# A change to a kernel

A Trainium2 kernel in Tile for eight cores. Each change is traced through the code before it is run; then its result is given, and at the end why.

## The inputs

From the reference program:

~~~python
D_MODEL = 2048
BATCH = 1
SEQ = 128
DEPTH = 2
DEC_BATCH = 1
DEC_SEQ = 512
PAST_LEN = 128
GRID_W = 64
N_HEADS = 16
N_KV_HEADS = 4
HEAD_DIM = 128
GROUP = N_HEADS // N_KV_HEADS
BRANCH = N_HEADS * HEAD_DIM
KV_W = N_KV_HEADS * HEAD_DIM
PROJ_W = 2 * BRANCH + 2 * KV_W
N_MIXERS = 2
N_WINDOW_LAYERS = (DEPTH + 1) // 2
WINDOW = 128
Q_BLOCK = 128
ROPE_THETA = 10000.0
EPS = 1e-6
NEG_INF = -1e30
kernel_name = "hybrid_dit_prefix_window_axial_gqa_step"
_drawn_inputs = setup_float32
def setup_float32(seed: int = 0) -> dict:
    key = jax.random.key(0)
    ks = jax.random.split(key, 14)
    f32 = jnp.float32
    cache_shape = (DEC_BATCH, DEPTH, PAST_LEN, N_KV_HEADS, HEAD_DIM)
    return {
        "x_prompt": jax.random.normal(ks[0], (BATCH, SEQ, D_MODEL), f32),
        "x_sample": jax.random.normal(ks[1], (DEC_BATCH, DEC_SEQ, D_MODEL), f32),
        "c": jax.random.normal(ks[2], (DEC_BATCH, D_MODEL), f32),
        "cache_k": jax.random.normal(ks[3], cache_shape, f32),
        "cache_v": jax.random.normal(ks[4], cache_shape, f32),
        "c_ctx": jax.random.normal(ks[5], (D_MODEL,), f32),
        "norm_g": 1.0 + 0.02 * jax.random.normal(ks[6], (DEPTH, D_MODEL), f32),
        "w_mod": 0.5 * D_MODEL ** -0.5 * jax.random.normal(ks[7], (DEPTH, D_MODEL, 3 * D_MODEL), f32),
        "b_mod": 0.02 * jax.random.normal(ks[8], (DEPTH, 3 * D_MODEL), f32),
        "w_in": D_MODEL ** -0.5 * jax.random.normal(ks[9], (DEPTH, D_MODEL, PROJ_W), f32),
        "q_norm_g": 1.0 + 0.02 * jax.random.normal(ks[10], (DEPTH, HEAD_DIM), f32),
        "k_norm_g": 1.0 + 0.02 * jax.random.normal(ks[11], (DEPTH, HEAD_DIM), f32),
        "sinks": jax.random.normal(ks[12], (N_WINDOW_LAYERS, N_HEADS), f32),
        "w_out": BRANCH ** -0.5 * jax.random.normal(ks[13], (DEPTH, BRANCH, D_MODEL), f32),
    }
def setup_float32(seed=0):
    import zlib
    import numpy as np
    out = dict(_drawn_inputs(seed))
    spreads = {}
    factors = {'cache_k': 5.351,
     'cache_v': 4.281,
     'norm_g': 2.9,
     'q_norm_g': 8.0,
     'k_norm_g': 2.82,
     'sinks': 8.0}
    for name, (base, spread) in spreads.items():
        noise = np.random.default_rng([zlib.crc32(name.encode()), seed]).standard_normal(out[name].shape)
        drawn = base * np.exp(spread * noise) if base else spread * noise
        out[name] = __import__('jax').numpy.asarray(drawn.astype(out[name].dtype))
    for name, factor in factors.items():
        out[name] = (out[name] * factor).astype(out[name].dtype)
    return out
def setup_inputs():
    return {k: jnp.asarray(v).astype(jnp.bfloat16) for k, v in setup_float32(0).items()}
~~~

## The kernel

This version passes the check below. Lines that stand in the diff are not repeated here, as marked.

~~~python
import math
import numpy as np
import ml_dtypes
from concourse import mybir
import concourse.bass as bass
AF = mybir.ActivationFunctionType
ALU = mybir.AluOpType
AX = mybir.AxisListType
BF = mybir.dt.bfloat16
F32 = mybir.dt.float32
HF = mybir.dt.float16
P = 128
NC8 = 8
KT = 16
NCH = 5
EPS = 1e-6
NEG = -1e30
def input_shard_spec():
    r8 = ("core_a", "core_b", "hbm")
    r4 = ("core_a", "core_b")
    return {
        "x_prompt": (None, None, r8),
        "x_sample": (None, None, r8),
        "norm_g": (None, r8),
        "sinks": (None, r8),
        "cache_k": (None, None, None, r4, None),
        "cache_v": (None, None, None, r4, None),
        "w_out": (None, None, r8),
    }
def _consts():
# ... lines 31 to 40 stand in the diff
    nxt = np.where(i[None, :] <= i[:, None], 0.0, NEG)
    m = np.concatenate([ident, prev, nxt], axis=1)
    return np.ascontiguousarray(t.astype(np.float32)), np.ascontiguousarray(m.astype(ml_dtypes.bfloat16))
def kernel(tc, ins, outs):
    nc = tc.nc
    pid = nc.sync.partition_id()
    cs_np, m_np = _consts()
    cs_d = nc.inline_tensor(cs_np, name="rope_tab")
    m_d = nc.inline_tensor(m_np, name="mask_tab")
    def after(ins_, *deps):
        for d in deps:
            tc.add_manual_dep(
                ins_.ins, d.ins.name,
                mybir.DependencyInfo(mybir.DependencyClass.Sync, mybir.DependencyReason.DATA),
                reason="load pacing",
            )
    with (
        tc.sbuf_pool(name="const", bufs=1) as cp,
        tc.sbuf_pool(name="wt", bufs=1) as wp,
        tc.sbuf_pool(name="xch", bufs=1) as xp,
        tc.sbuf_pool(name="act", bufs=1) as ap_,
        tc.sbuf_pool(name="wk", bufs=2) as wk,
        tc.psum_pool(name="ps", bufs=1) as pp,
    ):
        h_all = [xp.tile([P, NC8, 2 * P], HF, name=f"hT_{c}") for c in range(NCH)]
        y_all = [xp.tile([P, NC8, 2 * P], HF, name=f"yT_{c}") for c in range(NCH)]
        hT = [h_all, h_all]
        yT = [y_all, y_all]
        ssq0_all = xp.tile([NC8, NCH * P], F32, name="ssq0_all")
        ssq1_all = [xp.tile([NC8, P], F32, name=f"ssq1_all{c}") for c in range(NCH)]
        kv_all = [xp.tile([P, NC8, 2 * P], BF, name=f"kv_all{l}") for l in range(2)]
        shared = [t[:] for t in h_all + y_all + ssq1_all + kv_all] + [ssq0_all[:]]
# ... lines 73 to 79 stand in the diff
                s = cc.sems[sem_i[0]]
                sem_i[0] += 1
                inc = cc.remote_dma_broadcast_einops(dst, src, remote_sem=s, repeat=pattern)
                cc.wait_inc(s, inc, acquire=[dst])
            xtok = ap_.tile([P, NCH, 256], BF, name="xtok")
            nc.sync.dma_start(out=xtok[:, 0, :], in_=ins["x_prompt"][0])
# ... lines 86 to 96 stand in the diff
                    in_=ins["b_mod"][l].rearrange("(w r) -> w r", w=3)[:, bass.ds(pid * 256, 256)].rearrange(
# ... lines 98 to 163 stand in the diff
            nc.vector.memset(eps2[:, 1:2], 128.0 * EPS)
            nc.vector.memset(eps2[:, 2:3], 1.0)
            idh = cp.tile([P, P], HF, name="idh")
            nc.vector.tensor_copy(idh[:], ident)
            ones_b = cp.tile([P, P], BF, name="ones_b")
            nc.vector.memset(ones_b[:], 1.0)
            ones_f = cp.tile([NC8, P], F32, name="ones_f")
            nc.vector.memset(ones_f[:], 1.0)
            def ps(tag="pj", dt=HF):
                if tag == "pj":
                    return pp.tile([P, 512], F32, name="pj", bufs=2)
                if tag == "S":
                    return pp.tile([P, 1024], F32, name="S", bufs=2)
                if tag == "pt":
                    return pp.tile([P, 1024], dt, name="pt", bufs=1)
                if tag == "o":
                    return pp.tile([P, 512], F32, name="o", bufs=1)
            pt = ps("pt", BF)
            nc.tensor.transpose(pt[:, 0:48], rows[:], ident[0:48, 0:48])
            vec = cp.tile([P, 48], F32, name="vec")
            nc.vector.tensor_copy(vec[:], pt[:, 0:48])
            th_c = cp.tile([P, 32], F32, name="th_c")
            nc.vector.tensor_scalar(th_c[:], vec[:, 0:32], -80.0, None, op0=ALU.max)
            nc.scalar.activation(th_c[:], th_c[:], AF.Exp, scale=-1.0)
            nc.scalar.activation(th_c[:], th_c[:], AF.Ln, bias=eps2[:, 2:3])
            nc.scalar.activation(th_c[:], th_c[:], AF.Exp, scale=-1.0)
            sc = cp.tile([P, KT, 2], HF, name="sc")
            nc.vector.tensor_tensor(
                sc[:].rearrange("p k s -> p s k"), th_c[:].rearrange("p (s k) -> p s k", s=2),
                vec[:, 0:32].rearrange("p (s k) -> p s k", s=2), op=ALU.mult
            )
            x0T = ap_.tile([P, 2, NCH * P], BF, name="x0T")
            for g in range(0, 10, 5):
                pt = ps("pt", BF)
                for j in range(5):
                    nc.tensor.transpose(pt[:, j * P : (j + 1) * P], xtok[:, j, (g // 5) * P : (g // 5 + 1) * P], ident)
                nc.vector.tensor_copy(x0T[:, g // 5, :], pt[:, 0 : 5 * P])
            sq0 = ap_.tile([P, 2, NCH * P], BF, name="sq0")
            for h in range(2):
                nc.scalar.activation(sq0[:, h, :], x0T[:, h, :], AF.Square)
            row0 = cp.tile([1, NCH * P], F32, name="row0")
            for a, b in ((0, 512), (512, 640)):
                pr = ps()
                for h in range(2):
                    nc.tensor.matmul(pr[0:1, 0 : b - a], ones_b[:, 0:1], sq0[:, h, a:b], start=h == 0, stop=h == 1)
# ... lines 209 to 219 stand in the diff
                        )
                n = 2 * len(whichs)
                m = cp.tile([P, n, 2], F32, name=f"mod{l}_{whichs[0]}")
                b0 = 36 + 6 * l + 2 * whichs[0]
                nc.vector.tensor_tensor(
                    m[:], pm[:, 0 : 2 * n].rearrange("p (i s) -> p i s", s=2),
# ... lines 226 to 233 stand in the diff
                    nc.vector.tensor_scalar(a[:, h, :], m[:, 2 + h, :], 1.0, gv, op0=ALU.add, op1=ALU.mult)
                nc.vector.tensor_scalar(a[:], a[:], math.sqrt(2048.0), None, op0=ALU.mult)
                modv[l] = (a, m)
            def mod_gate(l):
                m = mod_gemv(l, (2,))
                return m
            def rs_from(pss, n, name):
                rs = wk.tile([P, n], F32, name=name, bufs=2 if n == P else 1)
                nc.scalar.activation(rs[:], pss, AF.Ln, bias=eps2[:, 0:1])
                nc.scalar.activation(rs[:], rs[:], AF.Exp, scale=-0.5)
                return rs
            def h_own(l, c, xT, rs):
                a, m = modv[l]
                s = 1 if c == 0 else 0
                ho = wk.tile([P, 2, P], HF, name="ho", bufs=3)
# ... lines 249 to 287 stand in the diff
                st["qT"] = [ap_.tile([P, 2, P], HF, name=f"qT{c}") for c in range(NCH)]
                st["sz"] = [ap_.tile([P, 2, P], BF, name=f"sz{c}") for c in range(NCH)]
                st["r3"] = [ap_.tile([P, 4], F32, name=f"r3_{c}") for c in range(NCH)]
                st["nr"] = [ap_.tile([P, 2], F32, name=f"nr_{c}") for c in range(NCH)]
                kT, v = st["kT"], st["v"]
                pt = ps("pt", BF)
                nc.tensor.transpose(pt[:, 0:P], kctx[:, l, :], ident)
                nc.vector.tensor_copy(kT[:, 5, :], pt[:, 0:P])
                last = {}
                def qkv(c):
                    pj = ps()
                    st["pj", c] = pj
                    for k in range(KT):
                        last["qkv", c] = nc.tensor.matmul(
                            pj[:], hT[l][c][:, k // 2, (k % 2) * P : (k % 2 + 1) * P], wq[l][:, k, :],
                            start=k == 0, stop=k == KT - 1,
                        )
                    r3 = st["r3"][c]
                    ss = wk.tile([P, 4], F32, name="ss", bufs=2)
                    junk = wk.tile([P, P], BF, name="junk", bufs=2)
                    for i in range(3):
                        nc.scalar.activation(junk[:], pj[:, i * P : (i + 1) * P], AF.Square, accum_out=ss[:, i : i + 1])
# ... lines 310 to 315 stand in the diff
                        nc.vector.tensor_tensor(
                            qk[:, 0:2, :], pj[:, 0:256].rearrange("p (h d) -> p h d", h=2), g3[:, 0:2, :], op=ALU.mult
                        )
                        nc.vector.scalar_tensor_tensor(
# ... lines 320 to 332 stand in the diff
                        pv = pj[:, 0:384].rearrange("p (h x f) -> p h x f", h=6, x=2)
                        tv = tb[:, b].rearrange("p h (a x f) -> p (h a) x f", a=2, x=2)
                        mv = m2[:].rearrange("p h (a x f) -> p (h a) x f", a=2, x=2)
                        for x in range(2):
                            nc.vector.tensor_tensor(mv[:, :, x, :], pv[:, :, 1 - x, :], tv[:, :, x, :], op=ALU.mult)
                        nc.vector.tensor_tensor(m1[:, 2, :], m1[:, 2, :], m2[:, 2, :], op=ALU.add)
                        nc.scalar.activation(qk[:, 2, :], m1[:, 2, :], AF.Copy, scale=r3[:, 2:3])
                        nc.vector.tensor_tensor(qk[:, 0:2, :], m1[:, 0:2, :], m2[:, 0:2, :], op=ALU.add)
                    nc.vector.tensor_scalar(st["nr"][c][:], r3[:, 0:2], -1.0, None, op0=ALU.mult)
                def kvout():
                    bcast(kv_all[l][:], st["kvo"][:].rearrange("p a b -> p (a b)"), "R p f -> S p R f")
                    for i in range(2):
                        nc.sync.dma_start(
                            out=outs[2 + i][0, l],
                            in_=kv_all[l][:].rearrange("p (j two) f -> p j two f", two=2)[:, :, 0, i * P : (i + 1) * P],
                        )
                def tr(c):
                    qk = st["qk", c]
                    pt = ps("pt")
                    for i in range(3):
                        nc.tensor.transpose(pt[:, i * P : (i + 1) * P], qk[:, i, :], idh[:])
                    nc.vector.tensor_copy(st["qT"][c][:].rearrange("p h t -> p (h t)"), pt[:, 0:256])
                    nc.vector.tensor_copy(kT[:, c, :], pt[:, 256:384])
                def zproj(c):
                    pj = ps()
                    for h in range(2):
                        for k in range(KT):
                            last["z", c] = nc.tensor.matmul(
                                pj[:, h * P : (h + 1) * P], wz[l][:, k, h * P : (h + 1) * P],
# ... lines 362 to 375 stand in the diff
                    if l == 0:
                        lo, hi = max(1, c - 1), min(4, c + 1)
                        masks = {}
                        if c - 1 >= 1:
                            masks[c - 1] = mprev
                        if c + 1 <= 4:
                            masks[c + 1] = mnext
                        return list(range(lo, hi + 1)) + [5], masks
                    return [1, 2, 3, 4, 5], {}
                def smax(c, h):
                    slots, masks = keys(c)
                    n = len(slots) * P
                    S = ps("S")
                    q = st["qT"][c][:, h, :]
                    j = 0
                    while j < len(slots):
                        s0 = slots[j]
                        if s0 in masks:
                            nc.tensor.matmul(S[:, j * P : (j + 1) * P], q, kT[:, s0, :], start=True, stop=False)
                            nc.tensor.matmul(S[:, j * P : (j + 1) * P], ident, masks[s0], start=False, stop=True)
                            j += 1
                            continue
                        e = j
                        while e < len(slots) and slots[e] == s0 + (e - j) and slots[e] not in masks and (e // 4) == (j // 4):
                            e += 1
                        nc.tensor.matmul(
                            S[:, j * P : e * P], q, kT[:, s0 : s0 + e - j, :].rearrange("p a b -> p (a b)"),
                            start=True, stop=True,
                        )
                        j = e
                    rm = wk.tile([P, 4], F32, name="rm", bufs=6)
                    nc.vector.reduce_max(rm[:, 0:1], S[:, 0:n], axis=AX.X)
                    if l == 0:
                        nc.vector.tensor_scalar(
                            rm[:, 1:2], rm[:, 0:1], st["nr"][c][:, h : h + 1], nsink[:, h : h + 1], op0=ALU.mult, op1=ALU.min
                        )
                    else:
                        nc.vector.tensor_scalar(rm[:, 1:2], rm[:, 0:1], st["nr"][c][:, h : h + 1], None, op0=ALU.mult)
                    Pm = wk.tile([P, 5 * P], HF, name="Pm", bufs=4)
                    nc.scalar.activation(
                        Pm[:, 0:n], S[:, 0:n], AF.Exp, bias=rm[:, 1:2], scale=st["r3"][c][:, h : h + 1], accum_out=rm[:, 2:3]
# ... lines 417 to 426 stand in the diff
                    if h == 0:
                        st["PT", c] = wk.tile([P, 5, 2, P], HF, name="PT", bufs=2)
                    PT, Pm = st["PT", c], st["Pm", c, h]
                    pt = ps("pt")
                    for j in range(len(slots)):
                        nc.tensor.transpose(pt[:, j * P : (j + 1) * P], Pm[:, j * P : (j + 1) * P], idh[:])
                    src = pt[:, 0:n].rearrange("p (j q) -> p j q", q=P)
                    if h == 0:
                        nc.vector.tensor_copy(PT[:, 0 : len(slots), h, :], src)
                    else:
                        nc.scalar.activation(PT[:, 0 : len(slots), h, :], src, AF.Copy)
                def pv(c):
                    slots, _ = keys(c)
                    PT = st["PT", c]
                    o = ps("o")
                    for j, s0 in enumerate(slots):
                        vv = vctx[:, l, :] if s0 == 5 else v[:, s0, :]
                        nc.tensor.matmul(
                            o[:, 0:256], vv, PT[:, j].rearrange("p h q -> p (h q)"), start=j == 0, stop=j == len(slots) - 1
                        )
# ... lines 447 to 472 stand in the diff
            def O0(c):
                s = 1 if c == 0 else 0
                pj = ps()
                for o in range(2):
                    for k in range(KT):
                        o0["last", c] = nc.tensor.matmul(
                            pj[:, o * P : (o + 1) * P], wo[0][:, k, o * P : (o + 1) * P],
                            yT[0][c][:, k // 2, (k % 2) * P : (k % 2 + 1) * P], start=k == 0, stop=k == KT - 1,
                        )
# ... lines 482 to 492 stand in the diff
                sq = o0["sq", c]
                for o in range(2):
                    nc.tensor.matmul(pr[0:1, 0:P], ones_b[:, 0:1], sq[:, o, :], start=o == 0, stop=o == 1)
                row = wk.tile([1, P], F32, name="row1", bufs=2)
                nc.vector.tensor_copy(row[:], pr[0:1, 0:P])
                bcast(ssq1_all[c][:], row[:], "R p f -> S (R p) f")
            def B0(c):
                pr2 = ps("o")
# ... lines 501 to 550 stand in the diff
                for k in range(KT):
                    nc.tensor.matmul(
# ... lines 553 to 570 stand in the diff
~~~

## The check

Each version is built for the chip and then run in the instruction-level simulator with its race detector on. The run must end, and the outputs must be finite and agree with the reference within bounds. A version can fail by a data race, a semaphore race, a deadlock, NaN or inf, wrong values, a read of memory that it has not written, or a refusal by the build. The simulator fills memory that was never written with NaN and refuses most reads of bytes that still belong to an earlier tile. Tile gives a tile its slot at its first write; tiles of one tag take their slots in the order in which the code first writes them, while other ready work may be reordered; a deadlock over slots is found when the kernel is built.

## Change 1, to the kernel above

~~~diff
--- before.py
+++ after.py
@@ -31,10 +31,13 @@
     row = np.repeat(np.arange(8), 64).astype(np.float32)
     col = np.tile(np.arange(64), 8).astype(np.float32)
     inv = (np.float32(10000.0) ** (-np.arange(32, dtype=np.float32) / np.float32(32))).astype(np.float32)
-    ang = np.stack([row[:, None] * inv, col[:, None] * inv], axis=1)
-    cos, sin = np.cos(ang), np.sin(ang)
-    t = np.stack([cos, sin, -sin], axis=0)
-    t = t.reshape(3, 4, P, 64).transpose(2, 0, 1, 3).reshape(P, 3 * 4 * 64)
+    rang, cang = row[:, None] * inv, col[:, None] * inv
+    t = np.zeros((P, 3, 5, 32), np.float32)
+    for b in range(4):
+        t[:, 0, b], t[:, 1, b] = np.cos(rang[b * P : (b + 1) * P]), np.sin(rang[b * P : (b + 1) * P])
+    t[:, 0, 4], t[:, 1, 4] = np.cos(cang[:P]), np.sin(cang[:P])
+    t[:, 2] = -t[:, 1]
+    t = t.reshape(P, 480)
     i = np.arange(P)
     ident = np.eye(P, dtype=np.float32)
     prev = np.where(i[None, :] >= i[:, None], 0.0, NEG)
@@ -73,7 +76,12 @@
         nsem = 1 + 2 * NCH + 2 * NCH + NCH + 2 + NCH
         with (
             tc.collective(replica_groups=[list(range(8))], shared_outs=shared, sems=nsem) as cc,
-            tc.manual_schedule(engines={mybir.EngineType.PE}),
+            tc.manual_schedule(
+                engines={
+                    mybir.EngineType.PE, mybir.EngineType.DVE, mybir.EngineType.Activation,
+                    mybir.EngineType.Pool, mybir.EngineType.SP,
+                }
+            ),
         ):
             sem_i = [0]
             def bcast(dst, src, pattern):
@@ -86,11 +94,48 @@
             nc.sync.dma_start(out=xtok[:, 1:5, :], in_=ins["x_sample"][0].rearrange("(b p) c -> p b c", p=P))
             msk = cp.tile([P, 3 * P], BF, name="msk")
             ident, mprev, mnext = msk[:, 0:P], msk[:, P : 2 * P], msk[:, 2 * P : 3 * P]
-            nc.sync.dma_start(out=msk[:], in_=m_d[:, :])
+            nc.scalar.dma_start(out=msk[:], in_=m_d[:, :])
             rows = cp.tile([48, P], BF, name="rows")
-            nc.sync.dma_start(out=rows[0:16, :], in_=ins["c"][0].rearrange("(k p) -> k p", p=P))
-            nc.sync.dma_start(out=rows[16:32, :], in_=ins["c_ctx"].rearrange("(k p) -> k p", p=P))
-            nc.sync.dma_start(out=rows[32:36, :], in_=ins["norm_g"].rearrange("l (h p) -> (l h) p", p=P))
+            nc.scalar.dma_start(out=rows[0:16, :], in_=ins["c"][0].rearrange("(k p) -> k p", p=P))
+            nc.scalar.dma_start(out=rows[16:32, :], in_=ins["c_ctx"].rearrange("(k p) -> k p", p=P))
+            nc.scalar.dma_start(out=rows[32:36, :], in_=ins["norm_g"].rearrange("l (h p) -> (l h) p", p=P))
+            wm = {}
+            wq = [wp.tile([P, KT, 512], BF, name=f"wq{l}") for l in range(2)]
+            wz, wo = {}, {}
+            hist = []
+            def paced(out, in_, depth=3):
+                d = nc.sync.dma_start(out=out, in_=in_)
+                if len(hist) >= depth:
+                    after(d, hist[-depth])
+                hist.append(d)
+            def load_mod(l, whichs, depth=3):
+                src = ins["w_mod"][l].rearrange("(k p) c -> p k c", p=P)
+                if 2 in whichs:
+                    wm[l, 2] = wp.tile([P, KT, 256], BF, name="wm_g")
+                else:
+                    wm[l, 0] = wp.tile([P, KT, 512], BF, name="wm_s")
+                for w in whichs:
+                    for k in range(0, KT, 4):
+                        dst = wm[l, 2][:, k : k + 4, :] if w == 2 else wm[l, 0][:, k : k + 4, w * 256 : (w + 1) * 256]
+                        paced(dst, src[:, k : k + 4, bass.ds(pid * 256 + w * 2048, 256)], depth)
+            def load_wq(l):
+                src = ins["w_in"][l].rearrange("(k p) c -> p k c", p=P)
+                for k in range(0, KT, 4):
+                    r = slice(k, k + 4)
+                    paced(wq[l][:, r, 0:256], src[:, r, bass.ds(pid * 256, 256)])
+                    paced(wq[l][:, r, 256:384], src[:, r, bass.ds((pid // 2) * 128 + 4096, 128)])
+                    paced(wq[l][:, r, 384:512], src[:, r, bass.ds((pid // 2) * 128 + 4608, 128)])
+            def load_wz(l):
+                src = ins["w_in"][l].rearrange("(k p) c -> p k c", p=P)
+                wz[l] = wp.tile([P, KT, 256], BF, name="wz")
+                for k in range(0, KT, 4):
+                    paced(wz[l][:, k : k + 4, :], src[:, k : k + 4, bass.ds(pid * 256 + 2048, 256)])
+            def load_wo(l):
+                src = ins["w_out"][l].rearrange("(k p) c -> p k c", p=P)
+                wo[l] = wp.tile([P, KT, 256], BF, name="wo")
+                for k in range(0, KT, 4):
+                    paced(wo[l][:, k : k + 4, :], src[:, k : k + 4, :])
+            load_mod(0, (0, 1), depth=6)
             for l in range(2):
                 nc.sync.dma_start(
                     out=rows[36 + 6 * l : 42 + 6 * l, :],
@@ -98,66 +143,22 @@
                         "w (h p) -> w h p", p=P
                     ),
                 )
-            wm = {}
-            wq = [wp.tile([P, KT, 512], BF, name=f"wq{l}") for l in range(2)]
-            wz, wo = {}, {}
-            def load_mod(l, whichs, deps=(), step=8, depth=0):
-                hist = []
-                src = ins["w_mod"][l].rearrange("(k p) c -> p k c", p=P)
-                if 2 in whichs:
-                    wm[l, 2] = wp.tile([P, KT, 256], BF, name="wm_g")
-                else:
-                    wm[l, 0] = wp.tile([P, KT, 512], BF, name="wm_s")
-                for w in whichs:
-                    for k in range(0, KT, step):
-                        if w == 2:
-                            dst = wm[l, 2][:, k : k + step, :]
-                        else:
-                            dst = wm[l, 0][:, k : k + step, w * 256 : (w + 1) * 256]
-                        d = nc.sync.dma_start(out=dst, in_=src[:, k : k + step, bass.ds(pid * 256 + w * 2048, 256)])
-                        after(d, *deps)
-                        if depth and len(hist) >= depth:
-                            after(d, hist[-depth])
-                        hist.append(d)
-            def load_win(l, k, n, deps=(), what="qkvz"):
-                src = ins["w_in"][l].rearrange("(k p) c -> p k c", p=P)
-                r = slice(k, k + n)
-                ds = []
-                if "z" in what and l not in wz:
-                    wz[l] = wp.tile([P, KT, 256], BF, name="wz")
-                if "q" in what:
-                    ds.append(nc.sync.dma_start(out=wq[l][:, r, 0:256], in_=src[:, r, bass.ds(pid * 256, 256)]))
-                if "k" in what:
-                    ds.append(nc.sync.dma_start(out=wq[l][:, r, 256:384], in_=src[:, r, bass.ds((pid // 2) * 128 + 4096, 128)]))
-                    ds.append(nc.sync.dma_start(out=wq[l][:, r, 384:512], in_=src[:, r, bass.ds((pid // 2) * 128 + 4608, 128)]))
-                if "z" in what:
-                    ds.append(nc.sync.dma_start(out=wz[l][:, r, :], in_=src[:, r, bass.ds(pid * 256 + 2048, 256)]))
-                for d in ds:
-                    after(d, *deps)
-            def load_wo(l, deps=()):
-                src = ins["w_out"][l].rearrange("(k p) c -> p k c", p=P)
-                wo[l] = wp.tile([P, KT, 256], BF, name="wo")
-                for k in range(0, KT, 8):
-                    d = nc.sync.dma_start(out=wo[l][:, k : k + 8, :], in_=src[:, k : k + 8, :])
-                    after(d, *deps)
-            load_mod(0, (0, 1), step=4, depth=3)
-            for k in range(0, KT, 8):
-                load_win(0, k, 8, what="z")
-            cst = cp.tile([P, 3, 4, 64], F32, name="cst")
+            load_wz(0)
+            cst = cp.tile([P, 3, 5, 32], F32, name="cst")
             gb = [cp.tile([P, 2, P], BF, name=f"gb{l}") for l in range(2)]
             snk = cp.tile([P, 2], BF, name="snk")
             kctx = cp.tile([P, 2, P], BF, name="kctx")
             vctx = cp.tile([P, 2, P], BF, name="vctx")
-            for k in range(0, KT, 4):
-                load_win(0, k, 4, what="qk")
-            nc.sync.dma_start(out=cst[:], in_=cs_d[:, :].rearrange("p (a b c) -> p a b c", a=3, b=4))
-            for l in range(2):
+            def load_small(l):
                 nc.sync.dma_start(out=gb[l][:, 0, :], in_=ins["q_norm_g"][l : l + 1, :].broadcast_to([P, P]))
                 nc.sync.dma_start(out=gb[l][:, 1, :], in_=ins["k_norm_g"][l : l + 1, :].broadcast_to([P, P]))
-            nc.sync.dma_start(out=snk[:], in_=ins["sinks"][0:1, :].broadcast_to([P, 2]))
-            for l in range(2):
                 nc.sync.dma_start(out=kctx[:, l, :], in_=ins["cache_k"][0, l, :, 0, :])
                 nc.sync.dma_start(out=vctx[:, l, :], in_=ins["cache_v"][0, l, :, 0, :])
+            nc.sync.dma_start(out=cst[:], in_=cs_d[:, :].rearrange("p (a b c) -> p a b c", a=3, b=5))
+            nc.sync.dma_start(out=snk[:], in_=ins["sinks"][0:1, :].broadcast_to([P, 2]))
+            load_small(0)
+            load_wq(0)
+            load_small(1)
             nc.scalar.preload_act_table_set("natural_log_exp_and_others")
             eps2 = cp.tile([P, 3], F32, name="eps2")
             nc.vector.memset(eps2[:, 0:1], 2048.0 * EPS)
@@ -209,11 +210,13 @@
                 nc.vector.tensor_copy(row0[:, a:b], pr[0:1, 0 : b - a])
             bcast(ssq0_all[:], row0[:], "R p f -> S (R p) f")
             modv = {}
-            def mod_gemv(l, whichs):
+            def mod_gemv(l, whichs, mid=None):
                 pm = ps("o")
                 for i, (w, h) in enumerate([(w, h) for w in whichs for h in range(2)]):
                     src = wm[l, 2] if w == 2 else wm[l, 0]
                     off = (0 if w == 2 else w * 256) + h * P
+                    if i == 2 and mid is not None:
+                        mid()
                     for k in range(KT):
                         nc.tensor.matmul(
                             pm[:, 2 * i : 2 * i + 2], src[:, k, off : off + P], sc[:, k, :], start=k == 0, stop=k == KT - 1
@@ -226,8 +229,8 @@
                     vec[:, b0 : b0 + n].unsqueeze(2).broadcast_to([P, n, 2]), op=ALU.add,
                 )
                 return m
-            def mod_ss(l):
-                m = mod_gemv(l, (0, 1))
+            def mod_ss(l, mid=None):
+                m = mod_gemv(l, (0, 1), mid)
                 a = cp.tile([P, 2, 2], F32, name=f"a{l}")
                 for h in range(2):
                     gv = vec[:, 32 + 2 * l + h : 33 + 2 * l + h]
@@ -249,39 +252,62 @@
                 for h in range(2):
                     t = wk.tile([P, P], F32, name="ho_t", bufs=2)
                     nc.vector.scalar_tensor_tensor(t[:], xT[:, h, :], a[:, h, s : s + 1], rs, op0=ALU.mult, op1=ALU.mult)
-                    nc.vector.tensor_scalar(ho[:, h, :], t[:], m[:, h, s : s + 1], None, op0=ALU.add)
+                    nc.scalar.activation(ho[:, h, :], t[:], AF.Identity, bias=m[:, h, s : s + 1])
                 bcast(hT[l][c][:], ho[:].rearrange("p a b -> p (a b)"), "R p f -> S p R f")
-            mod_ss(0)
+            def rsb():
+                for a, b in ((0, 512), (512, 640)):
+                    pr = ps()
+                    nc.tensor.matmul(pr[:, 0 : b - a], ones_f[:], ssq0_all[:, a:b], start=True, stop=True)
+                    rsb0.append(rs_from(pr[:, 0 : b - a], b - a, "rs1" if a else "rs0"))
             rsb0 = []
-            for a, b in ((0, 512), (512, 640)):
-                pr = ps()
-                nc.tensor.matmul(pr[:, 0 : b - a], ones_f[:], ssq0_all[:, a:b], start=True, stop=True)
-                rsb0.append(rs_from(pr[:, 0 : b - a], b - a, "rs1" if a else "rs0"))
+            mod_ss(0, mid=rsb)
+            warm = ps("S")
+            for i in range(10):
+                nc.tensor.matmul(warm[:, 0:512], wm[0, 0][:, i, 0:P], wm[0, 0][:, i, :], start=True, stop=True)
             for c in range(NCH):
                 rs = rsb0[0][:, c * P : (c + 1) * P] if c < 4 else rsb0[1][:, 0:P]
                 h_own(0, c, x0T[:, :, c * P : (c + 1) * P], rs)
+            pend = [[], []]
+            fill = []
+            def defer(fn):
+                pend[1].append(fn)
+            def flush():
+                pend[0], old = [], pend[0]
+                for fn in old:
+                    fn()
+                pend[0], pend[1] = pend[1], []
             def tables(l):
                 g3 = cp.tile([P, 3, P], F32, name=f"g3_{l}")
-                for i in range(2):
-                    nc.gpsimd.tensor_copy(g3[:, i, :], gb[l][:, 0, :])
-                nc.gpsimd.tensor_scalar(g3[:, 2, :], gb[l][:, 1, :], math.sqrt(128.0), None, op0=ALU.mult)
                 ta = cp.tile([P, 4, 3, P], F32, name="ta")
                 tb = cp.tile([P, 4, 3, P], F32, name="tb")
+                ops = []
+                def gains():
+                    nc.vector.tensor_copy(g3[:, 0:2, :], gb[l][:, 0:1, :].broadcast_to([P, 2, P]))
+                    nc.vector.tensor_scalar(g3[:, 2, :], gb[l][:, 1, :], math.sqrt(128.0), None, op0=ALU.mult)
+                ops.append(gains)
                 gv = g3[:].rearrange("p h (a x f) -> p h a x f", a=2, x=2)
-                for blk in range(4):
-                    tav = ta[:, blk].rearrange("p h (a x f) -> p h a x f", a=2, x=2)
-                    tbv = tb[:, blk].rearrange("p h (a x f) -> p h a x f", a=2, x=2)
+                def piece(dst, which, a, x, gx):
+                    dv = dst[:].rearrange("p b h (a x f) -> p b h a x f", a=2, x=2)[:, :, :, a, x, :]
+                    t = cst[:, which, 0:4, :] if a == 0 else cst[:, which, 4:5, :].broadcast_to([P, 4, 32])
+                    t = t.unsqueeze(2).broadcast_to([P, 4, 3, 32])
+                    g = gv[:, :, a, gx, :].unsqueeze(1).broadcast_to([P, 4, 3, 32])
+                    nc.vector.tensor_tensor(dv, t, g, op=ALU.mult)
+                for a in range(2):
                     for x in range(2):
-                        for dst, which, gx in ((tav, 0, x), (tbv, 2 if x == 0 else 1, 1 - x)):
-                            cv = cst[:, which, blk, :].rearrange("p (a f) -> p a f", a=2).unsqueeze(1).broadcast_to([P, 3, 2, 32])
-                            nc.gpsimd.tensor_tensor(dst[:, :, :, x, :], cv, gv[:, :, :, gx, :], op=ALU.mult)
-                return g3, ta, tb
+                        ops.append(lambda a=a, x=x: piece(ta, 0, a, x, x))
+                        ops.append(lambda a=a, x=x: piece(tb, 2 if x == 0 else 1, a, x, 1 - x))
+                return g3, ta, tb, ops
             nsink = cp.tile([P, 2], F32, name="nsink")
             sinkf = cp.tile([P, 2], F32, name="sinkf")
             nc.vector.tensor_copy(sinkf[:], snk[:])
             nc.vector.tensor_scalar(nsink[:], snk[:], -1.0, None, op0=ALU.mult)
             def layer_attn_in(l):
-                g3, ta, tb = tables(l)
+                g3, ta, tb, tops = tables(l)
+                if l == 0:
+                    for f in tops:
+                        f()
+                else:
+                    fill.extend(tops)
                 st = {}
                 st["kT"] = ap_.tile([P, 6, P], HF, name="kT")
                 st["v"] = ap_.tile([P, 5, P], HF, name="v")
@@ -310,6 +336,8 @@
                     nc.scalar.activation(ss[:, 0:3], ss[:, 0:3], AF.Ln, bias=eps2[:, 1:2])
                     nc.scalar.activation(r3[:, 0:3], ss[:, 0:3], AF.Exp, scale=-0.5)
                     nc.scalar.activation(v[:, c, :], pj[:, 384:512], AF.Copy)
+                    while fill:
+                        fill.pop(0)()
                     qk = wk.tile([P, 3, P], HF, name="qk", bufs=3)
                     st["qk", c] = qk
                     if c == 0:
@@ -320,13 +348,13 @@
                             qk[:, 2, :], pj[:, 256:384], r3[:, 2:3], g3[:, 2, :], op0=ALU.mult, op1=ALU.mult
                         )
                         kvo = wk.tile([P, 2, P], BF, name="kvo", bufs=1)
-                        nc.gpsimd.tensor_copy(kvo[:, 0, :], qk[:, 2, :])
-                        nc.gpsimd.tensor_copy(kvo[:, 1, :], v[:, c, :])
+                        nc.scalar.activation(kvo[:, 0, :], qk[:, 2, :], AF.Copy)
+                        nc.scalar.activation(kvo[:, 1, :], v[:, c, :], AF.Copy)
                         st["kvo"] = kvo
                     else:
                         b = c - 1
                         m1 = wk.tile([P, 3, P], F32, name="m1", bufs=2)
-                        m2 = wk.tile([P, 3, P], F32, name="m2", bufs=2)
+                        m2 = wk.tile([P, 3, P], F32, name="m2", bufs=1)
                         nc.vector.tensor_tensor(
                             m1[:], pj[:, 0:384].rearrange("p (h d) -> p h d", h=3), ta[:, b], op=ALU.mult
                         )
@@ -362,14 +390,14 @@
                                 hT[l][c][:, k // 2, (k % 2) * P : (k % 2 + 1) * P],
                                 start=k == 0, stop=k == KT - 1,
                             )
-                    th = wk.tile([P, 2, 256], F32, name="th", bufs=1)
+                    th = wk.tile([P, 2, 256], F32, name="th", bufs=2)
                     nc.vector.tensor_scalar(th[:, 0, :], pj[:, 0:256], -80.0, None, op0=ALU.max)
                     nc.scalar.activation(th[:, 1, :], th[:, 0, :], AF.Exp, scale=-1.0)
                     nc.scalar.activation(th[:, 1, :], th[:, 1, :], AF.Ln, bias=eps2[:, 2:3])
                     nc.scalar.activation(th[:, 1, :], th[:, 1, :], AF.Exp, scale=-1.0)
-                    nc.gpsimd.tensor_tensor(
+                    defer(lambda: nc.vector.tensor_tensor(
                         st["sz"][c][:].rearrange("p h t -> p (h t)"), th[:, 1, :], th[:, 0, :], op=ALU.mult
-                    )
+                    ))
                 def keys(c):
                     if c == 0:
                         return [0], {}
@@ -417,10 +445,13 @@
                     )
                     if l == 0:
                         nc.scalar.activation(rm[:, 3:4], sinkf[:, h : h + 1], AF.Exp, bias=rm[:, 1:2])
-                        nc.gpsimd.tensor_tensor(rm[:, 2:3], rm[:, 2:3], rm[:, 3:4], op=ALU.add)
-                    nc.vector.reciprocal(rm[:, 3:4], rm[:, 2:3])
-                    nc.gpsimd.tensor_scalar(Pm[:, 0:n], Pm[:, 0:n], rm[:, 3:4], None, op0=ALU.mult)
                     st["Pm", c, h] = Pm
+                    def norm():
+                        if l == 0:
+                            nc.vector.tensor_tensor(rm[:, 2:3], rm[:, 2:3], rm[:, 3:4], op=ALU.add)
+                        nc.vector.reciprocal(rm[:, 3:4], rm[:, 2:3])
+                        nc.vector.tensor_scalar(Pm[:, 0:n], Pm[:, 0:n], rm[:, 3:4], None, op0=ALU.mult)
+                    defer(norm)
                 def ptr(c, h):
                     slots, _ = keys(c)
                     n = len(slots) * P
@@ -447,26 +478,10 @@
                     yo = wk.tile([P, 256], HF, name="yo", bufs=3)
                     nc.vector.tensor_tensor(yo[:], o[:, 0:256], st["sz"][c][:].rearrange("p h t -> p (h t)"), op=ALU.mult)
                     bcast(yT[l][c][:], yo[:], "R p f -> S p R f")
-                def run(text):
-                    for tok in text.split():
-                        f, a = tok[0], [int(x) for x in tok[1:]]
-                        {"Q": qkv, "T": tr, "Z": zproj, "S": smax, "X": ptr, "V": pv}[f](*a)
-                return run, kvout, last
-            run, kvout, last = layer_attn_in(0)
-            run("Z0 Z1 Z2 Z3 Z4 Q0 Q1 T0 S00 S01")
-            load_mod(0, (2,), deps=[last["z", 4]])
-            load_wo(0, deps=[last["z", 4]])
-            load_mod(1, (0, 1), deps=[last["qkv", 0]])
-            run("Q2 T1 X00 X01 V0")
-            kvout()
-            run("Q3 T2 S10 S11")
-            for k in range(0, KT, 4):
-                load_win(1, k, 4, what="z" if k == 99 else "qk", deps=[last["qkv", 2 if k < 8 else 3]])
-            run("Q4 T3 X10 S20 X11 V1 S21")
-            gate0 = mod_gate(0)
-            run("T4 X20 S30 X21 V2 S31")
-            mod_ss(1)
-            run("X30 S40 X31 V3 S41")
+                return {"q": qkv, "t": tr, "z": zproj, "s": smax, "x": ptr, "v": pv, "k": kvout}
+            lay = {0: layer_attn_in(0)}
+            gates = {}
+            gateb = []
             x1T = ap_.tile([P, 2, NCH * P], F32, name="x1T")
             x1b = ap_.tile([P, 2, NCH * P], HF, name="sq0")
             o0 = {}
@@ -482,11 +497,11 @@
                 cs = slice(c * P, (c + 1) * P)
                 for o in range(2):
                     nc.vector.scalar_tensor_tensor(
-                        x1T[:, o, cs], pj[:, o * P : (o + 1) * P], gate0[:, o, s : s + 1], x0T[:, o, cs], op0=ALU.mult, op1=ALU.add
+                        x1T[:, o, cs], pj[:, o * P : (o + 1) * P], gates[0][:, o, s : s + 1], x0T[:, o, cs], op0=ALU.mult, op1=ALU.add
                     )
                 sq = wk.tile([P, 2, P], BF, name="sq1", bufs=2)
                 nc.scalar.activation(sq[:], x1T[:, :, cs], AF.Square)
-                nc.gpsimd.tensor_copy(x1b[:, :, cs], x1T[:, :, cs])
+                defer(lambda: nc.scalar.activation(x1b[:, :, cs], x1T[:, :, cs], AF.Copy))
                 o0["sq", c] = sq
             def R0(c):
                 pr = ps("o")
@@ -501,50 +516,24 @@
                 nc.tensor.matmul(pr2[:, 0:P], ones_f[:], ssq1_all[c][:], start=True, stop=True)
                 rs = rs_from(pr2[:, 0:P], P, "rs1")
                 h_own(1, c, x1T[:, :, c * P : (c + 1) * P], rs[:])
-            O0(0)
-            run("X40")
-            O0(1)
-            R0(0)
-            run("X41 V4")
-            O0(2)
-            R0(1)
-            B0(0)
-            for k in range(0, KT, 8):
-                load_win(1, k, 8, what="z", deps=[last["z", 4]])
-            load_mod(1, (2,), deps=[o0["last", 0]])
-            O0(3)
-            R0(2)
-            B0(1)
-            O0(4)
-            R0(3)
-            B0(2)
-            load_wo(1)
-            run, kvout, last = layer_attn_in(1)
-            run("Q0")
-            R0(4)
-            B0(3)
-            run("Q1 T0")
-            B0(4)
-            run("Q2 T1 S00 S01 Z0 Q3 T2 X00 X01 V0")
-            kvout()
-            gate1 = mod_gate(1)
-            run("Q4 T3 Z1 T4 S10")
-            gateb = []
-            for s in range(2):
-                pg = ps("o")
-                for h in range(2):
-                    dg = wk.tile([P, P], HF, name="dg", bufs=2)
-                    nc.vector.tensor_scalar(dg[:], ident, gate1[:, h, s : s + 1], None, op0=ALU.mult)
-                    nc.tensor.matmul(pg[:, h * P : (h + 1) * P], ones_b[:], dg[:], start=True, stop=True)
-                gt = cp.tile([P, 256], F32, name=f"gateb{s}")
-                nc.vector.tensor_copy(gt[:], pg[:, 0:256])
-                gateb.append(gt)
-            x1tok = ap_.tile([P, NCH, 256], HF, name="xtok")
-            for c in range(NCH):
+            def gateB():
+                for s in range(2):
+                    pg = ps("o")
+                    for h in range(2):
+                        dg = wk.tile([P, P], HF, name="dg", bufs=2)
+                        nc.vector.tensor_scalar(dg[:], ident, gates[1][:, h, s : s + 1], None, op0=ALU.mult)
+                        nc.tensor.matmul(pg[:, h * P : (h + 1) * P], ones_b[:], dg[:], start=True, stop=True)
+                    gt = cp.tile([P, 256], F32, name=f"gateb{s}")
+                    nc.vector.tensor_copy(gt[:], pg[:, 0:256])
+                    gateb.append(gt)
+            x1tok = {}
+            def X1(c):
+                if not x1tok:
+                    x1tok[0] = ap_.tile([P, NCH, 256], HF, name="xtok")
                 pt = ps("pt")
                 for h in range(2):
                     nc.tensor.transpose(pt[:, h * P : (h + 1) * P], x1b[:, h, c * P : (c + 1) * P], idh[:])
-                nc.vector.tensor_copy(x1tok[:, c, :], pt[:, 0:256])
+                nc.vector.tensor_copy(x1tok[0][:, c, :], pt[:, 0:256])
             def O1(c):
                 s = 1 if c == 0 else 0
                 pj = ps()
@@ -553,18 +542,34 @@
                         pj[:, 0:256], yT[1][c][:, k // 2, (k % 2) * P : (k % 2 + 1) * P], wo[1][:, k, :],
                         start=k == 0, stop=k == KT - 1,
                     )
-                t = wk.tile([P, 256], F32, name="ot", bufs=2)
+                t = wk.tile([P, 256], F32, name="ot", bufs=1)
                 nc.vector.tensor_tensor(t[:], pj[:, 0:256], gateb[s][:], op=ALU.mult)
                 oo = wk.tile([P, 256], BF, name="oo", bufs=2)
-                nc.vector.tensor_tensor(oo[:], t[:], x1tok[:, c, :], op=ALU.add)
+                nc.vector.tensor_tensor(oo[:], t[:], x1tok[0][:, c, :], op=ALU.add)
                 bcast(h_all[c][:].bitcast(BF), oo[:], "R p f -> S p R f")
                 dst = outs[0][0] if c == 0 else outs[1][0, (c - 1) * P : c * P, :]
                 nc.sync.dma_start(out=dst, in_=h_all[c][:].bitcast(BF).rearrange("p r f -> p (r f)"))
-            run("S11 Z2 X10 S20 X11 V1 S21 Z3 X20 S30 X21 V2 S31 Z4 X30 S40 X31 V3 S41")
-            O1(0)
-            run("X40")
-            O1(1)
-            run("X41 V4")
-            O1(2)
-            O1(3)
-            O1(4)
+            def gate(l):
+                gates[l] = mod_gate(l)
+            glob = {
+                "o": O0, "r": R0, "b": B0, "O": O1, "m": lambda: mod_ss(1), "g": gate, "Y": gateB, "I": X1,
+                "A": lambda: load_mod(0, (2,)), "B": lambda: load_wo(0), "C": lambda: load_mod(1, (0, 1)),
+                "D": lambda: load_wq(1), "E": lambda: load_wz(1), "F": lambda: load_mod(1, (2,)), "G": lambda: load_wo(1),
+            }
+            def run(text):
+                for tok in text.split():
+                    f, a = tok[0], [int(x) for x in tok[1:]]
+                    if f in glob:
+                        glob[f](*a)
+                    elif f == "N":
+                        lay[1] = layer_attn_in(1)
+                    elif f.islower():
+                        lay[0][f](*a)
+                    else:
+                        lay[1][f.lower()](*a)
+                    if f not in "ABCDEFG":
+                        flush()
+            run("z0 z1 z2 z3 z4 q0 q1 t0 s00 s01 A B C q2 t1 x00 x01 v0 D q3 t2 g0 s10 s11 q4 t3 x10 x11 v1 E F k s20 s21 t4")
+            run("m x20 x21 v2 s30 s31 o0 x30 x31 v3 s40 s41 o1 r0 x40 x41 v4 b0 o2 r1 b1 o3 r2 N Q0 o4 r3 b2 G Q1 r4 b3")
+            run("T0 S00 S01 b4 Q2 T1 Z0 X00 X01 V0 Q3 T2 Z1 K g1 Q4 T3 Z2 T4 S10 S11 Y I0 I1 I2 I3 I4 Z3")
+            run("X10 S20 X11 V1 S21 Z4 X20 S30 X21 V2 S31 O0 X30 S40 X31 V3 S41 O1 X40 X41 V4 O2 O3 O4")
~~~

### Trace

**Step 1. Inventory, in diff order.**
- `_consts`: table becomes `[P, 3, 5, 32]`, 480 columns: four row blocks and one column block.
- `manual_schedule`: all five engines, not PE alone.
- Loads: `msk` and `rows[0:36]` on the ACT queue; weights go through `paced` with one shared `hist`; tags `wz`, `wo`, `wm_g`, `wm_s`.
- `mod_gemv`/`mod_ss`: a `mid` callback; `rsb` uses `pj` banks while `pm` holds `o`. `warm` uses `S`.
- `h_own`: second op becomes ScalarE Identity with bias.
- `defer`/`flush`/`fill`; `tables` rebuilt on DVE; `kvo` and `x1b` on ACT.
- `m2` bufs 1, `th` bufs 2, `ot` bufs 1; `norm` and the `sz` product deferred.
- Token strings replace the explicit sequence; `X1`, `gateB` become functions.

**Step 2. Rope table.** Does the split give the same angles? Before, position n had row angle `row[n]*inv` and column angle `col[n]*inv`, axis a selecting them. Block 0 now reads `rang[0:128]`, block 3 `rang[384:512]`; each is (128, 32) into `t[:, 0, b]`. `col` is `np.tile(np.arange(64), 8)`, period 64, so every 128-row block has the same column angles as `cang[:P]`. `t[:, 2] = -t[:, 1]` keeps index 2 as minus sine. 3·5·32 = 480, matching `b=5`. Values are equal.

**Step 3. `piece` shapes.** For a = 0, `cst[:, which, 0:4, :]` is [P,4,32], expanded to [P,4,3,32]; for a = 1, `4:5` broadcasts to [P,4,32], then the same. `g` is [P,3,32] expanded over blocks. Output `[:, :, :, a, x, :]` is [P,4,3,32]. Each has three free dimensions, as many as the old [P,3,2,32] operands. The eight pieces cover a, x in {0,1} for `ta` and `tb`; `which` is 0 for `ta`, 2 or 1 for `tb`, with gain half `1 - x`. This is the old formula. All operands lie in SBUF.

**Step 4. Who writes the tables before use?** Layer 0 runs `tops` at once, `gains` first. Layer 1 puts them in `fill`; `while fill: fill.pop(0)()` runs inside the first `Q0`, before `qk` reads `g3`. Layer 1's `ta` takes layer 0's slot there; layer 0's last reader is `q4`, well before `N`. No gap.

**Step 5. Deferral by hand.** `flush` runs `pend[0]`, then moves `pend[1]` in. After `z0`: nothing runs, mult0 is pending. `z1` writes th1, then mult0 is emitted. `z2` writes a third `th`, taking th0's slot, whose last reader is already emitted; two bufs suffice. `z4`'s product follows `q0`.
Does each `norm` precede its `x`? `s01 A B C q2`: letters A to C skip `flush`, and norm01 comes after `q2`, before `x00`. `s21 t4`, `s31 o0 x30`, `s41 o1 r0 x40` hold. Layer 1: `S11 Y`, `S20 X11`, `S21 Z4 X20`, `S31 O0 X30`, `S41 O1 X40` hold. `Z0 X00 X01 V0` writes `sz` before `V0`; `Z4 X20` long before `V4`. `x1b` for chunk 4 follows `r3`, before `I4`. The closures bind function locals (`rm`, `Pm`, `n`, `th`, `cs`), so no late rebinding.

**Step 6. Can full manual order deadlock over slots?** The danger is a tile first written before the last access of the tile whose slot it takes.
- `qk` (3): `q0 q1 t0 q2 t1 q3 t2 q4 t3 t4` keeps two live.
- `Pm` (4): at most three, at `X10 S20 X11 V1 S21`.
- `sq1` (2): `o0 o1 r0 o2 r1 o3 r2 … o4 r3 … r4`; o2 follows r0.
- `kvo` (1): `k` precedes `Q0`.
- `kT`: layer 1's first write is at `N`, after `s41`; `v` after `v4`.
- `wm_g`: `g0` precedes `F`. `wm_s`: `mod_ss(0)` and `warm` precede `C`. `wz`: `z4` precedes `E`. `wo`: `o4` precedes `G`.
- `xtok`, `sq0`: old readers are in the prologue.
- PSUM: 2 + 4 + 1 + 1 banks; `rsb` takes only `pj` inside `pm`'s life, and `o` is never taken twice in one function's life.
Every such wait points backward in program order. `paced` also waits on an earlier SP transfer, so SP cannot block itself.

**Step 7. Data present per token.** `s10` needs kT 1, 2 and 5: `t2` precedes it. `s20` needs `t3`, `s30` needs `t4`; both hold. `S10` follows `T4`. `o0` needs `gates[0]` from `g0`. `b0` needs `modv[1]` from `m`. `Y` follows `g1`; `O0` follows `Y` and `I0`–`I4`. `glob` is tested first, so `o`/`O` and `m`, `g`, `r`, `b` do not collide with `lay` keys; `K` lowers to `k`.

**Step 8. Cross-core reuse of `h_all` and `y_all`.** Core A's `b0` overwrites core B's `h_all[0]`. Has B stopped reading? A's `B0` needs B's `ssq1`, sent after B's `r0` matmul; B's PE has all `z` and `q` before `o0`. The Trainium skill's TensorE page states that matmuls start and complete in program order. So B's reads are over.
The third write, `O1(c)`, needs B's layer-1 `yT(c)`, sent after `V(c)`. On B: Z0, Q0 before V0; Z1 before V1; Z2 before V2; Z3 before V3; Z4 before V4. Layer 1's `yT(c)` write follows `Q(c)`, whose input needed every core's `r(c)`, issued after its `O0(c)`. Ordered. The engine that carries `wait_inc` is not shown; all cores use one order, and each wait needs only the matching send, so no cross-core cycle appears.

**Step 9. Semaphore count.** 1 + 10 + 10 + 5 + 2 + 5 = 33; calls: ssq0 1, h 10, y 10, ssq1 5, kv 2, out 5. Exact.

**Step 10. Operands and space.** `AF.Identity` with a [P,1] bias computes `t + bias`, the old add; the Trainium skill's ScalarE page lists identity among the fillers in every table set. `pid` is used only on `nc.sync`. `warm` reads `wm[0, 0]` indices 0 to 9, all loaded, and is never read. `cst` falls 1152 bytes, `th` grows 2048, `m2` falls 1536, `ot` falls 1024: net smaller.

**Step 11. Weighing.** No certain fault was found. The riskiest new access is the overwrite of `h_all` during layer 1 in the new token order; it is closed by `Z3` and `Z4` standing before `V3` and `V4`, with `bcast` of `yT` between. The residue is unseen builder behaviour, such as double broadcasts. The forecast is a pass.

Verdict before the run: it passes the check (chance of passing: 88 in 100).

### Result

The version passed the check.

## Why change 1 passed

A near version deadlocked:

~~~text
concourse.bass_interp.DeadlockException: Deadlock detected!
Tile wz_963 (needed by I-964, InstDMACopy from kernel.py::107) is waiting for a slot of tag 'wz' (without tag= or offset=, a tile's tag is its name) of pool 'wt' (bufs=1); all of that tag's slots are held by wz_159.
Tile th_495 (needed by I-496, InstTensorScalarPtr from kernel.py::394) is waiting for a slot of tag 'th' (without tag= or offset=, a tile's tag is its name) of pool 'wk' (bufs=1); all of that tag's slots are held by th_457.
[cut]
~~~

From that version to this one:

~~~diff
--- before.py
+++ after.py
@@ -355,5 +355,5 @@
                         b = c - 1
                         m1 = wk.tile([P, 3, P], F32, name="m1", bufs=2)
-                        m2 = wk.tile([P, 3, P], F32, name="m2", bufs=2)
+                        m2 = wk.tile([P, 3, P], F32, name="m2", bufs=1)
                         nc.vector.tensor_tensor(
                             m1[:], pj[:, 0:384].rearrange("p (h d) -> p h d", h=3), ta[:, b], op=ALU.mult
@@ -391,5 +391,5 @@
                                 start=k == 0, stop=k == KT - 1,
                             )
-                    th = wk.tile([P, 2, 256], F32, name="th", bufs=1)
+                    th = wk.tile([P, 2, 256], F32, name="th", bufs=2)
                     nc.vector.tensor_scalar(th[:, 0, :], pj[:, 0:256], -80.0, None, op0=ALU.max)
                     nc.scalar.activation(th[:, 1, :], th[:, 0, :], AF.Exp, scale=-1.0)
@@ -543,5 +543,5 @@
                         start=k == 0, stop=k == KT - 1,
                     )
-                t = wk.tile([P, 256], F32, name="ot", bufs=2)
+                t = wk.tile([P, 256], F32, name="ot", bufs=1)
                 nc.vector.tensor_tensor(t[:], pj[:, 0:256], gateb[s][:], op=ALU.mult)
                 oo = wk.tile([P, 256], BF, name="oo", bufs=2)
@@ -572,4 +572,4 @@
             run("z0 z1 z2 z3 z4 q0 q1 t0 s00 s01 A B C q2 t1 x00 x01 v0 D q3 t2 g0 s10 s11 q4 t3 x10 x11 v1 E F k s20 s21 t4")
             run("m x20 x21 v2 s30 s31 o0 x30 x31 v3 s40 s41 o1 r0 x40 x41 v4 b0 o2 r1 b1 o3 r2 N Q0 o4 r3 b2 G Q1 r4 b3")
-            run("T0 S00 S01 b4 Q2 T1 X00 X01 V0 Z0 Q3 T2 Z1 K g1 Q4 T3 Z2 T4 S10 S11 Y I0 I1 I2 I3 I4 Z3")
+            run("T0 S00 S01 b4 Q2 T1 Z0 X00 X01 V0 Q3 T2 Z1 K g1 Q4 T3 Z2 T4 S10 S11 Y I0 I1 I2 I3 I4 Z3")
             run("X10 S20 X11 V1 S21 Z4 X20 S30 X21 V2 S31 O0 X30 S40 X31 V3 S41 O1 X40 X41 V4 O2 O3 O4")
~~~

The riskiest place is the deferred product in `zproj`, now that DVE also follows the written order. `defer` puts the `sz` product in `pend[1]`. The `flush` after `z0` only moves it to `pend[0]`, and the `flush` after `z1` emits it. So `z1`'s first write of `th` stands before `z0`'s last read on DVE.

With `name="th", bufs=2`, `z1` takes the second slot. `z2` takes the first one after the product of `z0` has been emitted, so each slot wait points backward.

The near version had `bufs=1`. Its message says that `th_495`, needed by I-496 (`InstTensorScalarPtr`), waits for the slot held by `th_457`. The waiting write is the `tensor_scalar` in `zproj`. With one slot `z1` is the first that must wait, so these are `z1` and `z0`. I-496 waits for a release that needs a later instruction in DVE's fixed order. The `wz_963` line likely follows from this: with two `pj` slots, `z3` cannot start, so `wz_159` keeps readers.

The rule comes from the message and the stated slot rule. The near version also had `V0 Z0`, so `pv` would read layer 1's `sz` for chunk 0 before any write. The deadlock hid this (not run). `Z0 X00 X01 V0` emits the product in the `flush` after `X00`.

On a chip. No chip run of this version is shown, and a pass in the simulator leaves that open.

The trace in hindsight. The forecast was right. Step 5 decided it: it ran the two queues by hand, found `th` safe with two slots, and placed layer 1's `sz` before `V0`.

Step 6 has one loose count and one false statement. "`Pm` (4): at most three" holds only as a bound, since the peak is two: each `X` releases one tile before the next `S` writes one, at `X10 S20 X11 V1 S21` too. "`o` is never taken twice in one function's life" is wrong: `gateB` calls `ps("o")` once for each `s`, two in all. It is harmless, since `gt` copies the first out before the second is written.

Step 8 left open which engine carries `wait_inc`. By the tools' source, by default it holds no engine; later accesses to the acquired buffer wait.

To carry over. When a tile's last read is deferred past the next step and its engine is put under manual order, step through the queue and count how many tiles of that tag are first written before each release. Check also that a deferred write is emitted before the token that reads it.
